# A change to a kernel

A Trainium2 kernel in raw Bass. Each change is traced through the code before it is run; then its result is given, and at the end why.

## The inputs

From the reference program:

~~~python
D_MODEL = 1024
BATCH = 1
SEQ = 512
DEPTH = 1
MLA_HEADS = 8
MLA_NOPE = 64
MLA_ROPE = 32
MLA_V = 64
MLA_QK = MLA_NOPE + MLA_ROPE
MLA_Q_RANK = 384
MLA_KV_RANK = 256
ROPE_THETA = 10000.0
NSA_HEADS = 8
NSA_KV_HEADS = 2
NSA_GROUP = NSA_HEADS // NSA_KV_HEADS
NSA_HEAD_DIM = 64
N_BRANCH = 3
CMP_BLOCK = 32
CMP_STRIDE = 16
CMP_HIDDEN = 128
SEL_BLOCK = 64
SEL_TOP_N = 16
WINDOW = 512
FORCE_SCORE = 1e4
REL_BUCKETS = 32
REL_MAX_DIST = 128
D_FF = 4 * D_MODEL
Q_BLOCK = 128
SEL_Q_BLOCK = 64
EPS = 1e-6
MLA_OUT = MLA_HEADS * MLA_V
NSA_OUT = NSA_HEADS * NSA_HEAD_DIM
MIX_WIDTH = MLA_OUT + NSA_OUT
IN_SPLIT_SIZES = (MLA_Q_RANK, MLA_KV_RANK, MLA_ROPE, NSA_HEADS * NSA_HEAD_DIM,
                  2 * N_BRANCH * NSA_KV_HEADS * NSA_HEAD_DIM, N_BRANCH * NSA_HEADS)
D_IN = sum(IN_SPLIT_SIZES)
kernel_name = "hymba_mla_nsa_hybrid_block"
_drawn_inputs = setup_inputs
def setup_inputs(seed: int = 0) -> dict:
    key = jax.random.key(seed)
    ks = jax.random.split(key, 21)
    L = DEPTH
    def nrm(k, shape, scale):
        return jax.random.normal(k, shape, jnp.float32) * scale
    def gain(k, shape):
        return 1.0 + 0.01 * jax.random.normal(k, shape, jnp.float32)
    return {
        "x": nrm(ks[0], (BATCH, SEQ, D_MODEL), 1.0),
        "ln1_g": gain(ks[1], (L, D_MODEL)),
        "w_in": nrm(ks[2], (L, D_MODEL, D_IN), D_MODEL ** -0.5),
        "mla_cq_norm_g": gain(ks[3], (L, MLA_Q_RANK)),
        "mla_ckv_norm_g": gain(ks[4], (L, MLA_KV_RANK)),
        "mla_w_uq": nrm(ks[5], (L, MLA_Q_RANK, MLA_HEADS * MLA_QK), MLA_Q_RANK ** -0.5),
        "mla_w_ukv": nrm(ks[6], (L, MLA_KV_RANK, MLA_HEADS * (MLA_NOPE + MLA_V)), MLA_KV_RANK ** -0.5),
        "mla_q_gain": gain(ks[7], (L, MLA_QK)),
        "mla_k_gain": gain(ks[8], (L, MLA_QK)),
        "nsa_q_gain": gain(ks[9], (L, NSA_HEAD_DIM)),
        "nsa_k_gain": gain(ks[10], (L, N_BRANCH, NSA_HEAD_DIM)),
        "nsa_cmp_pe": nrm(ks[11], (L, 2, CMP_BLOCK, NSA_HEAD_DIM), 0.1),
        "nsa_cmp_w1": nrm(ks[12], (L, 2, CMP_BLOCK * NSA_HEAD_DIM, CMP_HIDDEN), (CMP_BLOCK * NSA_HEAD_DIM) ** -0.5),
        "nsa_cmp_w2": nrm(ks[13], (L, 2, CMP_HIDDEN, NSA_HEAD_DIM), CMP_HIDDEN ** -0.5),
        "rel_bias": nrm(ks[14], (REL_BUCKETS, NSA_HEADS), 0.5),
        "grp_norm_mla": gain(ks[15], (L, MLA_OUT)),
        "grp_norm_nsa": gain(ks[16], (L, NSA_OUT)),
        "w_o": nrm(ks[17], (L, MIX_WIDTH, D_MODEL), MIX_WIDTH ** -0.5),
        "ln2_g": gain(ks[18], (L, D_MODEL)),
        "w_up": nrm(ks[19], (L, D_MODEL, D_FF), D_MODEL ** -0.5),
        "w_down": nrm(ks[20], (L, D_FF, D_MODEL), D_FF ** -0.5),
    }
def setup_inputs(seed=0):
    import zlib
    import numpy as np
    out = dict(_drawn_inputs(seed))
    spreads = {}
    factors = {'ln1_g': 4.749,
     'mla_cq_norm_g': 8.0,
     'mla_ckv_norm_g': 7.623,
     'mla_q_gain': 8.0,
     'mla_k_gain': 8.0,
     'nsa_q_gain': 8.0,
     'nsa_k_gain': 8.0,
     'grp_norm_mla': 8.0,
     'grp_norm_nsa': 8.0,
     'ln2_g': 7.643}
    for name, (base, spread) in spreads.items():
        noise = np.random.default_rng([zlib.crc32(name.encode()), seed]).standard_normal(out[name].shape)
        drawn = base * np.exp(spread * noise) if base else spread * noise
        out[name] = __import__('jax').numpy.asarray(drawn.astype(out[name].dtype))
    for name, factor in factors.items():
        out[name] = (out[name] * factor).astype(out[name].dtype)
    return out
~~~

## The kernel

This version passes the check below. Parts that the changes do not touch are left out, as marked.

~~~python
from contextlib import ExitStack
import concourse.bass as bass
import numpy as np
from concourse import mybir
F32 = mybir.dt.float32
F32R = mybir.dt.float32r
ALU = mybir.AluOpType
ACT = mybir.ActivationFunctionType
AX = mybir.AxisListType
P = 128
D_MODEL, SEQ, D_FF = 1024, 512, 4096
NT = SEQ // P
KD = D_MODEL // P
HEADS = 8
NOPE, ROPE, QK, VD = 64, 32, 96, 64
Q_RANK, KV_RANK = 384, 256
# ... lines 17 to 25 left out
IN_BLOCKS = {
    "cq": [(0, Q_RANK)],
    "ckv": [(Q_RANK, KV_RANK + ROPE)],
    "nq": [(Q_RANK + KV_RANK + ROPE, HEADS * HD)],
# ... lines 30 to 35 left out
def weight_pieces():
    out = []
    def add(what, count, width, split=True, first=0):
        out.extend((what, i, width, split) for i in range(first, count))
# ... lines 40 to 42 left out
    add("nq", 2, 2 * BLOCK_COLS["nq"])
    add("ukv", KV_RANK // P, HEADS * (NOPE + VD))
    add("nq", 4, 2 * BLOCK_COLS["nq"], first=2)
# ... lines 46 to 64 left out
class Signal:
    def __init__(self, nc, ctx, name, known, step=1):
        self.sem = ctx.enter_context(nc.semaphore(name))
        self.name, self.known, self.step, self.count = name, known, step, 0
    def mark(self, key=0):
        self.count += self.step
        self.known[self.name, key] = self.count
        return self.sem, self.step
    def at(self, key=0):
        return self.sem, self.known.get((self.name, key), self.step)
UNITS = [("mla", t, h) for t in range(NT) for h in range(HEADS)]
N_MLA = len(UNITS)
for _b, _t in (("sel", 3), ("win", 3), ("sel", 2), ("win", 2), ("cmp", 3), ("sel", 1), ("cmp", 2), ("win", 1), ("cmp", 1),
               ("sel", 0), ("win", 0), ("cmp", 0)):
    UNITS += [(_b, _t, h) for h in range(1 if _b == "cmp" else HEADS)]
OUTS = list(dict.fromkeys(u[0:2] for u in UNITS))
QK_ROWS = [(b, t) for b in ("uq", "ukv") for t in range(NT)]
TURN_AT = {4: QK_ROWS[-2], 8: QK_ROWS[-1]}
HEADS_AT = {1: QK_ROWS[-2], 5: QK_ROWS[-1]}
# ... lines 84 to 86 left out
WO_UNITS = [28, 28, 29, 29, 31, 31, 32, 32, 32, 33, 33, 34, 36, 37, 38, 41, 46, 47, 49, 52, 54, 56, 56, 57, 64, 68, 70, 72]
WO_AT = {}
for _n, _u in enumerate(WO_UNITS):
    WO_AT.setdefault(_u, []).append((*WO_JOBS[_n // 2], _n % 2))
LN2_AT = {3: (56, 60, 62), 2: (62, 68, 69)}
STARTED = 3
WO_LAST = {0: NT - 1, 1: 0}
WO_SPLIT = {0: 17 - N_MLA, 1: 27 - N_MLA, 2: 30 - N_MLA, 3: 20, 4: 29, 5: 38, 6: 40, 7: 42}
ROWS = [(b, t) for b in ("nkv", "cmp") for t in range(NT)]
def unit_of(row, piece_):
    return 2 + (4 * row + piece_) * 27 // 32
ROW_END = [unit_of(r, 3) for r in range(len(ROWS))]
NORM_AT = {ROW_END[0]: ("nkv", 0), ROW_END[1]: ("nkv", 1), 9: ("nq", 3), ROW_END[2]: ("nkv", 2), ROW_END[3]: ("nkv", 3),
           16: ("nq", 2), 19: ("nq", 1), 22: ("nq", 0)}
NORMS = list(NORM_AT.values())
# ... lines 102 to 115 stand in the diff
DENSE += [("nkv", t) for t in range(NT)] + [("cmp", t) for t in range(NT)]
DENSE += [("wo", *job) for job in WO_JOBS]
for _h in range(2):
    DENSE += [("up", _h, f) for f in range(UP_HALF)]
    DENSE += [("down", _h, c, i) for c in range(2) for i in range(UP_HALF // 2)]
def last_user(piece):
    what, i, _, _ = PIECES[piece]
    if what in ("uq", "ukv"):
        return (what, NT - 1, 1)
    if what == "wo":
        return ("wo", i // 4, WO_LAST[i // 4], i // 2 % 2)
    if what[0] == "up":
        return (*what, i)
    if what[0] == "down":
        return (*what, i)
# ... lines 131 to 135 left out
for _m, _n in enumerate(SPLITS[RING:]):
# ... lines 137 to 140 left out
    if _what == "wo":
        SPLIT_AT_UNIT.setdefault(N_MLA + WO_SPLIT[PIECES[_n][1]], []).append(_n)
    elif _g == ("wo", 0, NT - 1, 1):
        SPLIT_AT_UNIT.setdefault(N_MLA + 58, []).append(_n)
# ... lines 145 to 151 left out
def out_of(n):
    return OUTS.index(UNITS[n][0:2])
# ... lines 154 to 161 left out
def build(nc, a, out, known):
    with ExitStack() as ctx:
        base = (nc.sbuf_base + 63) // 64 * 64
        top = [base]
        def place(name, cols, dt=F32, at=None, parts=P):
            off = top[0] if at is None else at
            if at is None:
                top[0] += cols * 4
            assert off + cols * 4 <= nc.sbuf_usable_end, (name, off)
            return nc.alloc_sbuf_tensor_at(name, [parts, cols], dt, offset=off)[:, :]
# ... lines 172 to 178 left out
        w_lo = place("w_lo", RING * 1024, F32R).rearrange("p (s n) -> p s n", s=RING)
        act_hi = place("act_hi", KD * SEQ, F32R).rearrange("p (k s) -> p k s", k=KD)
        act_lo = place("act_lo", KD * SEQ, F32R).rearrange("p (k s) -> p k s", k=KD)
        r_mla = top[0]
        m_q = place("m_q", NT * HEADS * P).rearrange("p (t h s) -> p t h s", t=NT, h=HEADS)
        m_k = place("m_k", HEADS * SEQ).rearrange("p (h s) -> p h s", h=HEADS)
        m_v = place("m_v", NT * HEADS * VD).rearrange("p (t n) -> p t n", t=NT)
        n_q = place("n_q", 4 * SEQ).rearrange("p (r s) -> p r s", r=4)
        r_nk = top[0]
        n_k = place("n_k", 2 * SEQ).rearrange("p (b s) -> p b s", b=2)
        n_v = place("n_v", NT * 2 * P).rearrange("p (t b n) -> p t b n", t=NT, b=2)
        r_bias = top[0]
        bias = place("bias", HEADS * SEQ).rearrange("p (h s) -> p h s", h=HEADS)
        r_bias_c = top[0]
        bias_c = place("bias_c", NT * 2 * P).rearrange("p (t g n) -> p t g n", t=NT, g=2)
# ... lines 194 to 199 stand in the diff
        pt_far = place("pt_far", 4 * 512, at=base).rearrange("p (b n) -> p b n", b=4)
        ot_sum = place("ot_sum", P)
        raw_all = place("raw_row", 2 * 512)
        raw_row = raw_all.rearrange("p (b n) -> p b n", b=2)
        raw_cmp = raw_all.rearrange("p (t n) -> p t n", t=NT)
        square = place("square", 512)
        r_onsa = top[0]
        o_nsa = place("o_nsa", 2 * 512).rearrange("p (b n) -> p b n", b=2)
        r_mask = top[0] + 4 * CONST_AT["mask"][0]
        consts = place("consts", CONST_COLS)
        kr = place("kr", NT * ROPE).rearrange("p (t n) -> p t n", t=NT)
        gates = place("gates", NT * 24).rearrange("p (t n) -> p t n", t=NT)
        stats = place("stats", 385)
        tab_q = place("tab_q", NT * 128, at=r_onsa).rearrange("p (t n) -> p t n", t=NT)
        tab_k = place("tab_k", NT * 128, at=r_onsa + 2048).rearrange("p (t n) -> p t n", t=NT)
        ot_hi = [place(f"ot_hi{t}", 512, F32R, at=r_mla + 4096 * t).rearrange("p (c s) -> p c s", c=4) for t in range(NT)]
        ot_lo = [place(f"ot_lo{t}", 512, F32R, at=r_mla + 4096 * t + 2048).rearrange("p (c s) -> p c s", c=4) for t in range(NT)]
        gain_row = place("gain_row", D_MODEL, at=r_mla, parts=1)
        c_row = place("c_row", NT * (Q_RANK + KV_RANK), at=r_mla + 4096).rearrange("p (t n) -> p t n", t=NT)
        r_mk = r_mla + NT * HEADS * P * 4
# ... lines 220 to 228 left out
        qk_row = place("qk_row", 2 * HEADS * QK, at=base).rearrange("p (b n) -> p b n", b=2)
        qk_out = place("qk_out", HEADS * QK, at=base + 6144)
        qk_sq = place("qk_sq", HEADS * QK, at=base + 9216)
        rope_t = place("rope_t", HEADS * ROPE, at=base + 12288)
        nq_row = place("nq_row", 512, at=base + 13312)
# ... lines 234 to 243 left out
        q_pairs = {t: place(f"q_pairs{t}", HEADS * P, F32R, at=r).rearrange("p (h s) -> p h s", h=HEADS)
                   for t, r in ((3, base + 8192), (2, r_mv + 4096), (1, r_mv), (0, r_mv + 4096))}
        mix_row = place("mix_row", 2 * 512, at=r_mla).rearrange("p (b n) -> p b n", b=2)
        gate_t = place("gate_t", SEQ, at=r_bias_c, parts=24)
        z_buf = place("z_buf", 3 * 2 * 2 * N_CMP, at=r_mask).rearrange("p (a b n) -> p a b n", a=3, b=2)
        a_hi = place("a_hi", UP_HALF * SEQ, F32R, at=r_mla).rearrange("p (f s) -> p f s", f=UP_HALF)
        a_lo = place("a_lo", UP_HALF * SEQ, F32R, at=r_mla + UP_HALF * SEQ * 4).rearrange("p (f s) -> p f s", f=UP_HALF)
# ... lines 251 to 277 left out
        D, T, S, O = banks[0:2], banks[2:4], banks[4:6], banks[6:8]
# ... lines 279 to 289 left out
        dense_done, turned = signal("dense_done"), signal("turned")
        scores, mixed = signal("scores"), signal("mixed")
        pair_hi, pair_lo = signal("pair_hi"), signal("pair_lo")
        squares, copied, turn_hi = signal("squares"), signal("copied"), signal("turn_hi")
        probs, relu_done, a_hi_done = signal("probs"), signal("relu_done"), signal("a_hi_done")
        ot_copied, ot_rest, normed = signal("ot_copied"), signal("ot_rest"), signal("normed")
        act_pt, exp_small = signal("act_pt"), signal("exp_small")
        summed, scaled, turn_lo = signal("summed"), signal("scaled"), signal("turn_lo")
        lows, dve_pt, o_used = signal("lows"), signal("dve_pt"), signal("o_used")
# ... lines 299 to 305 left out
            return known.get(("bank", kind, key), 0)
        def raw_free(n):
            what, i, _, split = PIECES[n]
            if split:
                return lo_done.at(n)
            return turned.at(("hid", i // 2)) if i % 2 else taps_used.at(n)
        def used_by(n):
            what, i, _, _ = PIECES[n]
            last = {"uq": Q_RANK // P, "ukv": KV_RANK // P, "wo": 2}.get(what, 4)
            if what[0] == "up":
                return dense_done.at((*what, i))
            if what[0] == "down":
                return mixed.at((*what, NT - 1)) if i == UP_HALF // 2 - 1 else piece_used.at(n)
            if i % last < last - 1:
                return piece_used.at(n)
# ... lines 321 to 326 stand in the diff
            return pt_half[:, n % 4, :] if UNITS[n][1] < 2 else pt_far[:, n % 4, :]
        def pt_last(n):
            if n < N_MLA:
                return n - 4 if n >= 4 else None
            return n - 2 if n >= N_MLA + 2 else 2 * HEADS - 1
        def product_of(n):
            return mixed.at(n | 1 if n < N_MLA else n)
        def latent_bank(t):
            return (S + O)[t]
        def down_banks(half, c):
            return (D + T) if (half + c) % 2 == 0 else (S + O)
        def backwards(tiles):
            return tiles[:, :, ::-1]
        block = ctx.enter_context(nc.Block())
        @block.sync
        def _(sp):
# ... lines 343 to 345 left out
            for n, (what, i, width, split) in enumerate(PIECES):
# ... lines 347 to 351 left out
                if n == X_AGAIN:
                    sp.wait_ge(*scaled.at(("nq", 0)))
                    sp.wait_ge(*mixed.at(N_MLA - 1))
                    sp.wait_ge(*scores.at(UNITS.index(("win", NT - 1, HEADS - 1))))
# ... lines 356 to 368 left out
        def _(pool):
# ... lines 370 to 409 left out
            def rotate(name, t):
# ... lines 411 to 414 left out
                i = QK_ROWS.index((name, t))
                if i:
                    pool.wait_ge(*roped.at(QK_ROWS[i - 1]))
                pool.wait_ge(*scaled.at((name, t)))
# ... lines 419 to 424 left out
                pool.tensor_tensor(fin[:, :, NOPE:QK], fin[:, :, NOPE:QK], tmp, ALU.add).then_inc(*roped.mark((name, t)))
            pool.wait_ge(*dve_step.at("vec3"))
            pool.dma_start(vec_dram, bias_vec).then_inc(*vec_out.mark())
            head_rsqrt(*QK_ROWS[0])
            for i, key in enumerate(QK_ROWS[:-2]):
                head_rsqrt(*QK_ROWS[i + 1])
                rotate(*key)
            head_rsqrt(*QK_ROWS[-1])
            pool.wait_ge(*vec_out.at())
            pool.wait_ge(*dense_done.at(("ukv", NT - 1, 1)))
            pool.dma_start(bias, bass.AP(vec_dram.tensor, 0, [[1, P], [VEC, HEADS], [1, SEQ]])).then_inc(*bias_in.mark())
            def norm_rsqrt(key):
                j = NORMS.index(key) % 2
                n = 8 if key[0] == "nq" else 4
                pool.wait_ge(*summed.at(key))
# ... lines 440 to 446 stand in the diff
            def ot_rsqrt(t):
                pool.wait_ge(*dve_step.at(("ms", t)))
                pool.tensor_tensor(rs_mix[:, t:t + 1], ss_mix[:, t:t + 1], half_neg[:, 0:1], ALU.pow).then_inc(*rsqrt_done.mark(("mix", 0, t)))
            for n in range(N_MLA + 1):
                if n - 1 in HEADS_AT:
                    rotate(*HEADS_AT[n - 1])
                if n >= 1:
                    weigh(n - 1)
                if n - 2 in NORM_AT:
                    norm_rsqrt(NORM_AT[n - 2])
                if n in OT_RS:
                    ot_rsqrt(OT_RS[n])
            pool.wait_ge(*scores.at(N_MLA - 1))
            pool.memset(v_diag, 0.0)
            pool.memset(hid_v, 0.0)
# ... lines 462 to 487 left out
            for n, t in OT_RS.items():
                if n > N_MLA:
# ... lines 490 to 509 left out
        def _(act):
            act.dma_start(ident, a["consts"][:, 0:P]).then_inc(*ident_in.mark())
            def split_hi(n):
# ... lines 513 to 516 left out
                if PIECES[n][0] == "wo":
                    act.wait_ge(*consts_in.at())
                    for j, gain in enumerate(group_gains(n)):
                        ins = act.activation(w_hi[:, m % RING, 512 * j:512 * j + 512], raw[:, n % RAW, 512 * j:512 * j + 512], ACT.Copy, scale=gain)
# ... lines 521 to 592 left out
            def queries_out(t):
                act.wait_ge(*dense_done.at(("nq", t)))
                act.activation(n_q[:, :, t * P:(t + 1) * P], latent_bank(t).rearrange("p (r n) -> p r n", r=4),
                               ACT.Copy).then_inc(*copied.mark(("nq", t)))
            for i, (name, t) in enumerate(QK_ROWS):
# ... lines 598 to 603 left out
                if i >= 3:
                    for half in range(2):
                        turned_out(*QK_ROWS[i - 3], half)
                for c in range(2):
                    act.wait_ge(*dense_done.at((name, t, c)))
                    if i:
                        act.wait_ge(*summed.at(QK_ROWS[i - 1]))
                    act.activation(sq[:, 4 * c:4 * c + 4, :], src[c][:, :, 0:n], ACT.Square).then_inc(*squares.mark((name, t, c)))
                for c in range(2):
                    if i >= 2:
                        act.wait_ge(*roped.at(QK_ROWS[i - 2]))
                    if name == "ukv":
                        act.activation(m_v[:, t, 4 * c * VD:(4 * c + 4) * VD].rearrange("p (h n) -> p h n", h=4),
                                       src[c][:, :, NOPE:], ACT.Copy).then_inc(*copied.mark(("v", t, c)))
                    act.activation(row[:, 4 * c:4 * c + 4, 0:n], src[c][:, :, 0:n], ACT.Copy).then_inc(*copied.mark((name, t, c)))
                for m in ROW_SPLITS.get(i, ()):
                    split_hi(SPLITS[m])
                if i < 2:
                    latent_hi("ckv", 2 * i)
                    latent_hi("ckv", 2 * i + 1)
                if i > NT:
                    queries_out(i - NT - 1)
            for half in range(2):
                turned_out(*QK_ROWS[-3], half)
            queries_out(NT - 1)
            def exp_unit(n):
# ... lines 630 to 642 stand in the diff
                nk = 2 * P if kind == "cmp" else (t + 1) * P
                act.wait_ge(*turned.at(("p", n)))
                if pt_last(n) is not None:
                    act.wait_ge(*product_of(pt_last(n)))
                act.activation(pt_of(n)[:, 0:nk], TD[bank_of("T", ("p", n))][:, 0:nk], ACT.Copy).then_inc(*act_pt.mark(n))
            def compress_in(t):
                act.wait_ge(*dense_done.at(("cmp", t)))
                bank = D[bank_of("D", ("cmp", t))]
                act.wait_ge(*scaled.at(("nkv", NT - 2 + t // 2)))
                act.activation(raw_cmp[:, t, :], bank[:, 0:256], ACT.Copy).then_inc(*copied.mark(("raw", t)))
                act.activation(gates[:, t, :], bank[:, 256:280], ACT.Exp, scale=-1.0).then_inc(*copied.mark(("cmp", t)))
            def norm_in(key):
                b, t = key
                i = NORMS.index(key)
                if square_before(key):
                    act.wait_ge(*summed.at(square_before(key)))
                if b == "nq":
# ... lines 660 to 662 left out
                if t >= 2:
                    act.wait_ge(*scaled.at((b, t - 2)))
# ... lines 665 to 675 left out
                    act.wait_ge(*summed.at(square_before(("mix", 0, t))))
                act.activation(square, O[t % 2], ACT.Square).then_inc(*squares.mark(("mix", 0, t)))
            def pair_his(n):
                if n in PAIR_KEYS:
                    t = PAIR_KEYS[n]
                    cols = slice(t * P, (t + 1) * P)
                    act.wait_ge(*dense_done.at(("cmp", t)))
                    act.wait_ge(*dve_step.at(("turned", ("nkv", t))))
                    for g in range(2):
                        for half in range(2):
                            ins = act.activation(act_hi[64 * half:64 * half + 64, 4 + g:8:2, cols], n_k[64 * g:64 * g + 64, :, cols], ACT.Copy)
                    ins.then_inc(*pair_hi.mark(("k", t)))
                if n in PAIR_QUERIES:
                    t = PAIR_QUERIES[n]
                    dst = q_pairs[t]
# ... lines 691 to 697 stand in the diff
                    act.activation(dst[64:128, 4:8, :], n_q[64:128, :, t * P:(t + 1) * P], ACT.Copy).then_inc(*pair_hi.mark(("q", t)))
            def mla_step(n):
                if n in TURN_AT:
                    for half in range(2):
                        turned_out(*TURN_AT[n], half)
                if n - 1 in NORM_AT:
                    norm_in(NORM_AT[n - 1])
                if n - 1 in ROW_END[NT:]:
                    compress_in(ROW_END.index(n - 1) - NT)
                for m in UNIT_SPLITS.get(n, ()):
                    split_hi(SPLITS[m])
            def top_taps(t):
                act.wait_ge(*turned.at(("taps", t)))
                bank = TD[bank_of("T", ("taps", t))][:, 0:2 * P].rearrange("p (j s) -> p j s", j=2)
                for i in range(2):
                    act.activation(tap_planes[0:HD, 2 * i:2 * i + 2, t * P:(t + 1) * P], bank[HD * i:HD * i + HD, :, :],
                                   ACT.Copy).then_inc(*copied.mark(("taps", t, i)))
            def mix_square(g, t):
                i = MIXES.index((g, t))
                if i:
                    act.wait_ge(*squares.at(("mix", *MIXES[i - 1])))
                else:
                    act.wait_ge(*summed.at(SQUARE_USERS[-1]))
                act.activation(square, o_nsa[:, t % 2, :], ACT.Square, accum_out=ss_mix[:, g * NT + t:g * NT + t + 1]).then_inc(*squares.mark(("mix", g, t)))
            def ln_square(t):
                act.wait_ge(*x2_done.at((1, t, 1)))
                if t < NT - 1:
                    act.wait_ge(*squares.at(("ln2", t + 1)))
                act.activation(ln2_sq, x[:, t, :], ACT.Square, accum_out=ss_ln[:, t:t + 1]).then_inc(*squares.mark(("ln2", t)))
            def ln_his(t):
                for half in range(2):
# ... lines 729 to 735 stand in the diff
                u = n - N_MLA
                pair_his(n)
                if n < N_MLA:
                    mla_step(n)
                if n in OT_HI:
                    ot_out(OT_HI[n])
                if u in (1, 3, 5, 7):
                    top_taps(u // 2)
                if u in (15, 19):
                    kv = (u - 15) // 4
                    act.wait_ge(*dve_step.at(("z", kv)))
                    act.activation(z_buf[:, 1, kv, :], z_buf[:, 0, kv, :], ACT.Exp, scale=-1.0).then_inc(*exp_small.mark(kv))
                done = n - 5
                if done >= N_MLA and (done < last) and UNITS[done][0] == "cmp" and UNITS[done][1] > 0:
                    t = UNITS[done][1]
# ... lines 751 to 753 left out
                if done >= N_MLA and UNITS[done][0] == "cmp" and UNITS[done][1]:
                    t = UNITS[done][1]
# ... lines 756 to 786 left out
        def _(dve):
# ... lines 788 to 808 left out
            def ln1_rows(t):
                dve.wait_ge(*rsqrt_done.at(("ln1", t)))
                for half in range(2):
# ... lines 812 to 816 left out
                    dve.scalar_tensor_tensor(ln_row[:, t % 2, cols], x[:, t, cols], rs_ln[:, t:t + 1], D[half],
                                             ALU.mult, ALU.mult).then_inc(*scaled.mark(("ln1", t, half)))
            def ln2_rows(t):
# ... lines 820 to 822 left out
                dve.scalar_tensor_tensor(ln2_row[:, t % 2, :], x[:, t, :], rs_ln[:, t:t + 1], gain_ln2, ALU.mult, ALU.mult).then_inc(*scaled.mark(("ln2", t)))
# ... lines 824 to 838 left out
            def latent_row(name, t):
# ... lines 840 to 842 left out
                dve.scalar_tensor_tensor(c_row[:, t, lo:hi], c_row[:, t, lo:hi], rs_c[:, c:c + 1], gain_c[:, lo:hi],
                                         ALU.mult, ALU.mult).then_inc(*scaled.mark((name, t)))
# ... lines 845 to 882 left out
            def head_rows(name, t):
# ... lines 884 to 893 left out
                dve.tensor_tensor(row[:, :, 0:n], row[:, :, 0:n], rs.unsqueeze(2).to_broadcast([P, HEADS, n]),
                                  ALU.mult).then_inc(*scaled.mark((name, t)))
# ... lines 896 to 900 left out
                dve.wait_ge(*scaled.at((name, t)))
                dve.tensor_tensor(fin, row, tab[:, t, 0:QK].unsqueeze(1).to_broadcast([P, HEADS, QK]),
                                  ALU.mult).then_inc(*dve_step.mark(("gain", name, t)))
            head_sums(*QK_ROWS[0])
            for i, key in enumerate(QK_ROWS):
# ... lines 906 to 908 left out
                if i + 1 < len(QK_ROWS):
                    head_sums(*QK_ROWS[i + 1])
                for m in ROW_SPLITS.get(i + 1, ())[0:2]:
                    split_lo(SPLITS[m])
                if i + 2 < len(QK_ROWS):
# ... lines 914 to 916 left out
            def low_unit(n):
                kind, t, h = UNITS[n]
                b, nk = n % 2, (t + 1) * P
                bank = S[n % 2]
                dve.wait_ge(*scores.at(n))
                if n >= 2:
                    dve.wait_ge(*probs.at(n - 2))
                if kind == "cmp":
                    s = s_buf[:, b, 0:256]
# ... lines 926 to 937 left out
                other = const("mask")[:, SEQ - nk:] if kind == "mla" else bias[:, h, SEQ - nk:]
                dve.tensor_tensor_reduce(s_buf[:, b, 0:nk], bank[:, 0:nk], other, 1.0, LEAST, ALU.add, ALU.min,
                                         neg_max[:, m:m + 1]).then_inc(*lows.mark(n))
            def pt_out(n):
                kind, t, h = UNITS[n]
                nk = 2 * P if kind == "cmp" else (t + 1) * P
                dve.wait_ge(*turned.at(("p", n)))
                if pt_last(n) is not None:
                    dve.wait_ge(*product_of(pt_last(n)))
                dve.tensor_copy(pt_of(n)[:, 0:nk], TD[bank_of("T", ("p", n))][:, 0:nk]).then_inc(*dve_pt.mark(n))
            def out_row(kind, t):
# ... lines 949 to 951 left out
                n = max(i for i, u in enumerate(UNITS) if u[0] == kind and u[1] == t)
                dve.wait_ge(*probs.at(n))
# ... lines 954 to 980 left out
            def nsa_sum(key):
                j = NORMS.index(key) % 2
                n = 8 if key[0] == "nq" else 4
# ... lines 984 to 986 left out
            def nsa_row(key):
# ... lines 988 to 990 left out
                n = 8 if b == "nq" else 4
                rs = rs_row[:, 8 * j:8 * j + n]
                row = (nq_row if b == "nq" else raw_row[:, t % 2, 0:n * HD]).rearrange("p (h n) -> p h n", h=n)
                dve.wait_ge(*rsqrt_done.at(key))
                if b == "nq":
# ... lines 996 to 1004 left out
                else:
                    dve.wait_ge(*roped.at(QK_ROWS[-1]))
                if b == "nq" and t == NT - 1:
                    dve.wait_ge(*turned.at((*QK_ROWS[-1], 1)))
                fin = o_nsa[:, j, :]
                if b == "nq":
                    gain = const("g_nq").unsqueeze(1).unsqueeze(1).to_broadcast([P, 2, 4, HD])
                    dve.tensor_tensor(fin.rearrange("p (r g n) -> p g r n", r=4, g=2), row.rearrange("p (g r) n -> p g r n", g=2),
                                      gain, ALU.mult).then_inc(*scaled.mark(key))
                else:
                    gain = const("g_nk")[:, HD:3 * HD].rearrange("p (b n) -> p b n", b=2).unsqueeze(2).to_broadcast([P, 2, 2, HD])
                    dve.tensor_tensor(fin[:, 0:256].rearrange("p (b g n) -> p b g n", b=2, g=2), row.rearrange("p (b g) n -> p b g n", b=2),
                                      gain, ALU.mult).then_inc(*scaled.mark(key))
            def nsa_turned(key):
                b, t = key
                k = 4 if b == "nq" else 2
                dve.wait_ge(*turned.at(key))
                dst = (n_q if b == "nq" else n_k)[:, :, t * P:(t + 1) * P]
                src = TD[bank_of("T", key)][:, 0:k * P].rearrange("p (k s) -> p k s", k=k)
                dve.tensor_copy(dst, backwards(src) if b == "nq" else src).then_inc(*dve_step.mark(("turned", key)))
# ... lines 1025 to 1030 left out
            def pair_los(n):
# ... lines 1032 to 1041 left out
                if n - 1 in PAIR_QUERIES:
                    t = PAIR_QUERIES[n - 1]
# ... lines 1044 to 1063 left out
            def unit_den(n):
                d = UNITS[n][2] + 8 * (out_of(n) % 4)
                dve.wait_ge(*probs.at(n))
# ... lines 1067 to 1143 left out
                    if kv == 0:
                        dve.wait_ge(*pool_step.at("zeros"))
                        dve.tensor_tensor(hid_k.rearrange("p (g c) -> p g c", g=2)[:, :, 0:N_CMP], z, r, ALU.mult).then_inc(*dve_step.mark("hid_k"))
                    else:
                        dve.tensor_tensor(hid_v[:, :, 0:N_CMP], z, r, ALU.mult).then_inc(*dve_step.mark("hid_v"))
            def residual(g, t, c):
                dve.wait_ge(*dense_done.at(("wo", g, t, c)))
                xs = x[:, t, 512 * c:512 * c + 512]
                if g == 0:
                    dve.wait_ge(*x_back.at(NT - 1))
                    dve.wait_ge(*rsqrt_done.at(("mix", 0, t)))
                    dve.scalar_tensor_tensor(xs, D[bank_of("D", ("wo", g, t, c))], rs_mix[:, t:t + 1], xs,
                                             ALU.mult, ALU.add).then_inc(*x2_done.mark((g, t, c)))
                    return
                dve.wait_ge(*x2_done.at((0, t, c)))
# ... lines 1159 to 1165 stand in the diff
                if n < last:
                    low_unit(n)
                compress(n - N_MLA)
                pair_los(n)
                if n < N_MLA:
                    mla_step(n)
                if n >= 1 and n - 1 < N_MLA:
                    unit_den(n - 1)
                if n in OT_LO:
                    ot_low(OT_LO[n])
                if n in OT_MS:
                    ot_mean(OT_MS[n])
                if n - 1 >= N_MLA and n - 1 < last and UNITS[n - 1][0] == "cmp":
                    t, m = UNITS[n - 1][1], out_of(n - 1)
                    dve.wait_ge(*probs.at(n - 1))
                    dve.tensor_reduce(den[:, 8 * (m % 4):8 * (m % 4) + 8], p_buf[:, (n - 1) % 2, 0:256].rearrange("p (h c) -> p h c", h=HEADS),
                                      AX.X, ALU.add).then_inc(*dve_step.mark(("den", t)))
                done = n - 5
                if done >= N_MLA and done < last:
                    kind, t, h = UNITS[done]
# ... lines 1186 to 1189 left out
                for g, t, c, j in WO_AT.get(n - N_MLA, ()):
# ... lines 1191 to 1193 left out
                if done >= N_MLA and done < last and UNITS[done][0] == "cmp":
                    mix_lows(1, UNITS[done][1])
                for t in (3, 2):
                    if n - N_MLA == LN2_AT[t][1]:
                        dve.wait_ge(*gain2_in.at())
                        ln2_rows(t)
                    if n - N_MLA == LN2_AT[t][2]:
# ... lines 1201 to 1233 left out
        def _(pe):
# ... lines 1235 to 1256 left out
            def turn(key, tiles, freed_by, kind="T", step=P):
                bank = take(kind, key, freed_by)
                if kind == "D":
                    known["bank", "T", key] = 2 + known["bank", "D", key]
                for i, tile in enumerate(tiles):
                    k, m = tile.shape
                    ins = pe.transpose(bank[0:m, i * step:i * step + k], tile, ident[0:k, 0:k])
                ins.then_inc(*turned.mark(key))
            def turn_ln(name, t, kind="T"):
                rows_ = ln_row if name == "ln1" else ln2_row
                for half in range(2):
                    if name == "ln1":
                        pe.wait_ge(*scaled.at((name, t, half)))
                    elif half == 0:
                        pe.wait_ge(*scaled.at((name, t)))
                    turn((name, t, half), [rows_[:, t % 2, (4 * half + k) * P:(4 * half + k + 1) * P] for k in range(4)],
# ... lines 1273 to 1301 left out
            def turn_heads(name, t):
                pe.wait_ge(*roped.at((name, t)))
                for half in range(2):
                    turn((name, t, half), [qk_out[:, (4 * half + h) * QK:(4 * half + h + 1) * QK] for h in range(4)],
# ... lines 1306 to 1321 left out
            def turn_latent(name, t):
                lo, n = (0, 3) if name == "cq" else (Q_RANK, 2)
                pe.wait_ge(*scaled.at((name, t)))
                turn((name, t), [c_row[:, t, lo + k * P:lo + (k + 1) * P] for k in range(n)], (turn_lo, (name, t)))
# ... lines 1326 to 1334 left out
            for half in range(2):
                bank = take("D", ("gain", half), (scaled, ("ln1", NT - 1, half)))
# ... lines 1337 to 1363 left out
            def query_part(i, t):
                if i == 0:
                    pe.wait_ge(*copied.at(("ckv", t)))
                h, l = piece("nq", i)
# ... lines 1368 to 1371 left out
                if i == 3:
                    ins.then_inc(*dense_done.mark(("nq", t)))
                elif t == NT - 1:
                    used(ins, "nq", i)
            for i in range(len(QK_ROWS)):
                for c in range(2):
                    expand(*QK_ROWS[i], c)
# ... lines 1379 to 1383 left out
                if i >= 2:
                    turn_heads(*QK_ROWS[i - 2])
# ... lines 1386 to 1397 left out
            def score_unit(n):
                kind, t, h = UNITS[n]
                nk = (t + 1) * P
                bank = S[n % 2]
                if n >= 2:
                    pe.wait_ge(*(dve_step.at(("c0", UNITS[n - 2][1])) if UNITS[n - 2][0] == "cmp" else lows.at(n - 2)))
                if n - 2 - N_MLA in TAIL_READ:
                    pe.wait_ge(*dve_step.at(TAIL_READ[n - 2 - N_MLA]))
                compress_tail(n - N_MLA)
                if n < 2:
                    pe.wait_ge(*copied.at(("nq", n)))
                if kind == "mla":
                    if h % 4 == 0:
                        pe.wait_ge(*copied.at(("turned", ("ukv", t, h // 4))))
                    ins = pe.matmul(bank[:, 0:nk], m_q[0:QK, t, h, :], m_k[0:QK, h, 0:nk], start=True, stop=True)
                elif kind == "cmp":
                    by_row = bank[:, 0:2 * P].rearrange("p (g r c) -> p r g c", g=2, r=4)
                    for r in range(4):
                        ins = pe.matmul(by_row[:, r], n_q[:, r, t * P:(t + 1) * P], k_cmp, start=True, stop=True)
                else:
                    if kind == "sel" and h == 0:
                        pe.wait_ge(*pair_lo.at(("q", t)))
                        pe.wait_ge(*pair_lo.at(("k", t)))
                    at = 4 + 2 * int(kind == "win") + h // 4
                    pe.matmul(bank[:, 0:nk], q_pairs[t][:, h, :], act_hi[:, at, 0:nk], start=True, stop=False)
                    ins = pe.matmul(bank[:, 0:nk], q_pairs[t][:, h, :], act_lo[:, at, 0:nk], start=False, stop=True)
                ins.then_inc(*scores.mark(n))
            def turn_unit(n):
# ... lines 1426 to 1432 stand in the diff
                bank = O[m % 2]
                pe.wait_ge(*(act_pt if n % 2 == 0 else dve_pt).at(n))
                if h == 0 or kind == "cmp":
                    k2, t2 = OUTS[m - 2]
                    pe.wait_ge(*(dve_step.at(("ms", t2)) if k2 == "mla" else o_used.at((k2, t2)) if k2 == "sel" else dve_step.at(("o", k2, t2))))
                if kind == "cmp":
                    for g in range(2):
                        ins = pe.matmul(bank[:, 256 * g:256 * g + 256], pt_of(n)[:, g * P:(g + 1) * P], v_diag[:, g, :], start=True, stop=True)
                else:
                    for j in range(t + 1):
                        v = n_v[:, j, int(kind == "win"), HD * (h // 4):HD * (h // 4) + HD]
                        ins = pe.matmul(bank[:, 64 * h:64 * h + 64], pt_of(n)[:, j * P:(j + 1) * P], v, start=j == 0, stop=j == t)
                ins.then_inc(*mixed.mark(n))
            def mix_pair(n):
                _, t, h = UNITS[n]
                pe.wait_ge(*act_pt.at(n))
                pe.wait_ge(*dve_pt.at(n + 1))
                if h == 0:
                    pe.wait_ge(*(copied.at(("nq", 2 + t)) if t < 2 else dve_step.at(("ms", t - 2))))
                for j in range(t + 1):
                    for i in range(2):
                        ins = pe.matmul(O[t % 2][64 * i:64 * i + 64, P * (h // 2):P * (h // 2) + P], m_v[:, j, (h + i) * VD:(h + i + 1) * VD],
                                        pt_of(n + i)[:, j * P:(j + 1) * P], start=j == 0, stop=j == t)
                ins.then_inc(*mixed.mark(n + 1))
# ... lines 1457 to 1459 left out
            def turn_nsa(key):
                b, t = key
                pe.wait_ge(*scaled.at(key))
                turn(key, [o_nsa[:, NORMS.index(key) % 2, k * P:(k + 1) * P] for k in range(4 if b == "nq" else 2)], (dve_step, ("turned", key)))
            def turn_taps(t):
                turn(("taps", t), [raw_cmp[:, t, j * P:(j + 1) * P] for j in range(2)], (dve_step, ("taps", t, 1)), kind="D")
# ... lines 1466 to 1481 left out
            def turn_mix(g, t):
                pe.wait_ge(*(mixed_last.at() if (g, t) == (1, 0) else mix_done.at((g, t))))
                turn(("mix", g, t), [mix_row[:, MIXES.index((g, t)) % 2, k * P:(k + 1) * P] for k in range(4)],
                     (turn_lo, ("mix", g, t)), kind="D")
            def compress(u):
# ... lines 1487 to 1490 left out
                if u == 3:
                    pe.wait_ge(*dve_step.at(("g1", NT - 1)))
                    turn("gt", [gates[:, t, :] for t in range(NT)], (dve_step, "gt"), kind="D")
                if u == 5:
                    pe.wait_ge(*dve_step.at("gt"))
                    turn("gates", [gate_t[:, t * P:(t + 1) * P] for t in range(NT)], (dve_step, "gates"), kind="D", step=24)
                if u in (7, 8):
                    g = u - 7
                    pe.wait_ge(*biasc_in.at(HEADS - 1))
                    turn(("bc", g), [bias_ct[:, g, t * P:(t + 1) * P] for t in reversed(range(NT))], (dve_step, ("bc", g)), kind="D")
# ... lines 1501 to 1528 left out
                    pe.matmul(dst, h[:, ws], act_lo[:, k, cols], start=False, stop=False)
                    ins = pe.matmul(dst, l[:, ws], act_hi[:, k, cols], start=False, stop=k == KD - 1)
                return ins
            last = len(UNITS)
            for n in range(last + 10):
                if n == N_MLA:
                    pe.wait_ge(*dve_step.at(("turned", NORMS[-1])))
                if n < last:
                    if UNITS[n] == ("cmp", NT - 1, 0):
                        pe.wait_ge(*dve_step.at("k_cmp"))
                    score_unit(n)
                if n < N_MLA:
                    for r, key in enumerate(ROWS):
                        here = [i for i in range(4) if unit_of(r, i) == n]
                        if here:
                            project(*key, here)
# ... lines 1545 to 1555 stand in the diff
                if n in OT_SUM:
                    ot_squares(OT_SUM[n])
                if n - 9 >= N_MLA and n - 9 < last and UNITS[n - 9][0] == "cmp":
                    turn_mix(1, UNITS[n - 9][1])
                for job in WO_AT.get(n - N_MLA, ()):
                    project_out(*job)
                for t in (3, 2):
                    if n - N_MLA == LN2_AT[t][2]:
                        turn_ln("ln2", t, kind="D")
                if n == last + 6:
                    pe.wait_ge(*turn_lo.at(("ln2", 2, 1)))
                    up(0, 0, slice(2 * P, SEQ))
            turn_ln("ln2", 1)
            for c in range(2):
                for j in range(2):
# ... lines 1571 to 1625 left out
    return np.eye(P, dtype=np.float32), mask, rope.reshape(P, -1), onehot
# ... lines 1627 to 1673 left out
~~~

## The check

Each version is built for the chip and then run in the instruction-level simulator with its race detector on. The run must end, and the outputs must be finite and agree with the reference within bounds. A version can fail by a data race, a semaphore race, a deadlock, NaN or inf, wrong values, a read of memory that it has not written, or a refusal by the build. The simulator fills memory that was never written with NaN and refuses most reads of bytes that still belong to an earlier tile.

## Change 1, to the kernel above

~~~diff
--- before.py
+++ after.py
@@ -102,14 +102,14 @@
 NQ_BLOCKS = {0: [(0, 0), (0, 1)], 1: [(0, 2), (0, 3)], 2: [(1, 0)], 3: [(1, 1), (1, 2), (1, 3)]}
 for _t in range(NT):
     NQ_BLOCKS[4 + _t] = [(2, _t), (3, _t)]
-OT_HI, OT_LO, OT_SUM, OT_MS, OT_RS = ({HEADS * t + HEADS + d: t for t in range(NT)} for d in (4, 5, 7, 8, 9))
+OT_HI, OT_LO, OT_SUM, OT_MS, OT_RS = ({HEADS * t + HEADS + d: t for t in range(NT)} for d in (5, 6, 8, 9, 10))
 SQUARE_USERS = sorted([(n + 1, 0, key) for n, key in NORM_AT.items()] + [(n, 1, ("mix", 0, t)) for n, t in OT_HI.items()])
 SQUARE_USERS = [key for _, _, key in SQUARE_USERS]
 def square_before(key):
     i = SQUARE_USERS.index(key)
     return SQUARE_USERS[i - 1] if i else None
 PAIR_KEYS = {ROW_END[4 + t] + 1: t for t in range(NT)}
-PAIR_QUERIES = {25: 3, N_MLA + 13: 2, N_MLA + 23: 1, N_MLA + 46: 0}
+PAIR_QUERIES = {27: 3, N_MLA + 13: 2, N_MLA + 23: 1, N_MLA + 46: 0}
 DENSE = [("cq", t) for t in range(NT)] + [("ckv", t) for t in range(NT)]
 DENSE += [("uq", t, c) for t in range(NT) for c in range(2)]
 DENSE += [("ukv", t, c) for t in range(NT) for c in range(2)]
@@ -194,6 +194,9 @@
         r_work = top[0]
         s_buf = place("s_buf", 2 * 512).rearrange("p (b n) -> p b n", b=2)
         p_buf = place("p_buf", 2 * 512).rearrange("p (b n) -> p b n", b=2)
+        p_near = place("p_near", 2 * P, at=base + 15360).rearrange("p (b n) -> p b n", b=2)
+        p_mid = place("p_mid", 2 * 512, at=base + 8192).rearrange("p (b n) -> p b n", b=2)
+        p_far = place("p_far", 2 * 512, at=base + 12288).rearrange("p (b n) -> p b n", b=2)
         pt_all = place("pt_buf", 2 * 512)
         pt_buf = pt_all.rearrange("p (b n) -> p b n", b=2)
         pt_half = pt_all.rearrange("p (b n) -> p b n", b=4)
@@ -321,6 +324,12 @@
             return dense_done.at(last_user(n))
         def up_bank(half, f):
             return ((S + O) if half == 0 else (D + T))[f % 4]
+        def p_of(n):
+            if n < N_MLA and n % 4 >= 2:
+                return (p_near, p_mid, p_mid, p_far)[UNITS[n][1]][:, n % 4 - 2, :]
+            return p_buf[:, n % 2, :]
+        def p_last(n):
+            return n - 4 if n < N_MLA + 2 else n - 2
         def pt_of(n):
             if n >= N_MLA:
                 return pt_buf[:, n % 2, :]
@@ -440,7 +449,7 @@
                 rsqrt(key, rs_row[:, 8 * j:8 * j + n], ss_row[:, 8 * j:8 * j + n], HD)
             def weigh(n):
                 kind, t, h = UNITS[n]
-                p = p_buf[:, n % 2, 0:(t + 1) * P]
+                p = p_of(n)[:, 0:(t + 1) * P]
                 d = h + 8 * (out_of(n) % 4)
                 pool.wait_ge(*dve_step.at(("rden", n)))
                 pool.tensor_scalar(p, p, rden[:, d:d + 1], 1.0, ALU.mult, ALU.mult).then_inc(*normed.mark(n))
@@ -630,13 +639,17 @@
                 kind, t, h = UNITS[n]
                 nk = 2 * P if kind == "cmp" else (t + 1) * P
                 act.wait_ge(*lows.at(n))
-                if n >= 2:
-                    act.wait_ge(*turned.at(("p", n - 2)))
+                if n == 2 * HEADS - 6:
+                    act.wait_ge(*turned.at((*QK_ROWS[-1], 1)))
+                if n == N_MLA - 6:
+                    act.wait_ge(*scaled.at(("nq", 0)))
+                if p_last(n) >= 0:
+                    act.wait_ge(*turned.at(("p", p_last(n))))
                 if kind == "cmp":
-                    act.activation(p_buf[:, n % 2, 0:nk], s_buf[:, n % 2, 0:nk], ACT.Exp, scale=-1.0).then_inc(*probs.mark(n))
+                    act.activation(p_of(n)[:, 0:nk], s_buf[:, n % 2, 0:nk], ACT.Exp, scale=-1.0).then_inc(*probs.mark(n))
                 else:
                     m, d = (h + 8 * out_of(n)) % 16, h + 8 * (out_of(n) % 4)
-                    act.activation(p_buf[:, n % 2, 0:nk], s_buf[:, n % 2, 0:nk], ACT.Exp, scale=-1.0,
+                    act.activation(p_of(n)[:, 0:nk], s_buf[:, n % 2, 0:nk], ACT.Exp, scale=-1.0,
                                    bias=neg_max[:, m:m + 1], accum_out=den[:, d:d + 1]).then_inc(*probs.mark(n))
             def pt_out(n):
                 kind, t, h = UNITS[n]
@@ -691,7 +704,7 @@
                     if n >= N_MLA:
                         act.wait_ge(*(scores.at(UNITS.index(("win", 2, HEADS - 1))) if t == 0 else mixed.at(N_MLA - 1)))
                     else:
-                        act.wait_ge(*turned.at((*QK_ROWS[-1], 1)))
+                        act.wait_ge(*turned.at(("p", 3 * HEADS - 1)))
                     act.wait_ge(*dve_step.at(("turned", ("nq", t))))
                     act.activation(dst[0:64, 0:4, :], n_q[0:64, :, t * P:(t + 1) * P], ACT.Copy)
                     act.activation(dst[0:64, 4:8, :], n_q[64:128, :, t * P:(t + 1) * P], ACT.Copy)
@@ -729,7 +742,9 @@
                     to_hi(("ln2", t, half), act_hi[:, 4 * half:4 * half + 4, t * P:(t + 1) * P], 4, P)
             last = len(UNITS)
             for n in range(last + 6):
-                if n - 3 >= 0 and n - 3 < last and (n - 3) % 2 == 0:
+                if n - 4 >= 0 and n - 4 < N_MLA and (n - 4) % 2 == 0:
+                    pt_out(n - 4)
+                if n - 3 >= N_MLA and n - 3 < last and (n - 3) % 2 == 0:
                     pt_out(n - 3)
                 if n - 1 >= 0 and n - 1 < last:
                     exp_unit(n - 1)
@@ -1159,7 +1174,9 @@
                 dve.tensor_tensor(xs, D[bank_of("D", ("wo", g, t, c))], xs, ALU.add).then_inc(*x2_done.mark((g, t, c)))
             last = len(UNITS)
             for n in range(last + 9):
-                if n - 3 >= 0 and n - 3 < last and (n - 3) % 2 == 1:
+                if n - 4 >= 0 and n - 4 < N_MLA and (n - 4) % 2 == 1:
+                    pt_out(n - 4)
+                if n - 3 >= N_MLA and n - 3 < last and (n - 3) % 2 == 1:
                     pt_out(n - 3)
                 if n == N_MLA:
                     dve.wait_ge(*bias_in.at())
@@ -1426,7 +1443,7 @@
                 kind, t, h = UNITS[n]
                 pe.wait_ge(*(normed if kind == "mla" else probs).at(n))
                 count = 2 if kind == "cmp" else t + 1
-                turn(("p", n), [p_buf[:, n % 2, j * P:(j + 1) * P] for j in range(count)], (act_pt if n % 2 == 0 else dve_pt, n))
+                turn(("p", n), [p_of(n)[:, j * P:(j + 1) * P] for j in range(count)], (act_pt if n % 2 == 0 else dve_pt, n))
             def mix_unit(n):
                 kind, t, h = UNITS[n]
                 m = out_of(n)
@@ -1545,11 +1562,13 @@
                 if n in TURN_AT:
                     turn_heads(*TURN_AT[n])
                 compress(n - N_MLA)
-                if n - 4 >= 0 and n - 4 < N_MLA and (n - 4) % 2:
-                    mix_pair(n - 5)
+                if n - 5 >= 0 and n - 5 < N_MLA and (n - 5) % 2:
+                    mix_pair(n - 6)
                 if n - 4 >= N_MLA and n - 4 < last:
                     mix_unit(n - 4)
-                if n - 2 >= 0 and n - 2 < last:
+                if n - 3 >= 0 and n - 3 < N_MLA:
+                    turn_unit(n - 3)
+                if n - 2 >= N_MLA and n - 2 < last:
                     turn_unit(n - 2)
                 if n - 4 in NORM_AT:
                     turn_nsa(NORM_AT[n - 4])
~~~

### Trace

1. Hunks in order.
 - `OT_HI … OT_RS`: offsets 4,5,7,8,9 become 5,6,8,9,10. `PAIR_QUERIES` key 25 becomes 27.
 - Placements at `base`: `p_near` +15360..16384, `p_mid` +8192..12288, `p_far` +12288..16384.
 - `p_of`, `p_last`: P-tile choice and its previous user.
 - Pool `weigh`: uses `p_of`.
 - ACT `exp_unit`: two guards (n = 10, n = 26), and `turned` of `p_last(n)`.
 - ACT `pair_his`: wait becomes `turned.at(("p", 23))`.
 - ACT and DVE loops: MLA `pt_out` moves from n-3 to n-4.
 - PE: `turn_unit` reads `p_of`; MLA `mix_pair` and `turn_unit` come one trip later.

2. Shapes. `p_near` is 2x128 and serves t = 0, where nk = 128. `p_mid` serves t = 1, 2 with nk at most 384 of 512. `p_far` serves t = 3 with nk = 512. `n % 4 - 2` is 0 or 1. Transpose slices end at (t+1)*128, exactly what exp wrote. All are SBUF fp32, legal for ACT, Pool and PE. The overlays leave `top` unchanged.

3. Does `p_last` name the true previous user? For n < 32, n % 4 < 2 picks `p_buf[n % 2]`, so 0,4,…,28 share slot 0 and 1,5,…,29 slot 1. Units 2, 6 share `p_near[0]`; 10, 14, 18, 22 share `p_mid[0]`; 26, 30 share `p_far[0]`. Distance is 4 throughout. Units 32, 33 return to `p_buf` after 28, 29: `n < N_MLA + 2` gives n-4. Unit 34 gives 32. Units 0..3 have a negative value and no earlier user. The in-place `weigh(n)` lies between probs and `turned` of unit n through `normed`, so `turned` covers it.

4. `p_near` at +15360. Printed neighbours: `nq_row` is 2048 bytes from +13312, ending at +15360; `rope_t` ends at 13312. No overlap. `p_far[1]` (14336..16384) covers `p_near`, whose last user is unit 7; exp(26) waits `turned(p,22)`, later on the same PE counter. Lines 172-178 and 234-243 may place more at `base`; they are left out.

5. `p_mid` against `qk_out` (6144..9216) and `qk_sq` (9216..12288). First writer is exp(10), as `2 * HEADS - 6` = 10. It waits `turned.at((*QK_ROWS[-1], 1))`, the PE's last read of `qk_out`; that transpose waited on `roped`, behind the DVE gain, sums and squares. Is there a cycle? PE makes that turn at trip 8 (`TURN_AT`), while exp(10) is ACT trip 11. None.

6. `p_far` against `rope_t` and `nq_row`. The last printed `nq_row` user is norm ("nq",0), `NORM_AT` 22; its final read marks `scaled(("nq",0))`, and exp(26) waits for exactly that. Could the wait hang? PE trip 26 runs `turn_nsa`, which waits for the same value, before scores(27). DVE must therefore reach it before low_unit(27), so before unit_den(26) needs exp(26). No cycle.

7. `q_pairs[3]` is +8192..12288, the same bytes as `p_mid`. The last `p_mid` tiles are 22 and 23. ACT trip 27 waits `turned(p,23)`, which PE issues at trip 26; PE turns 22 first. The removed wait for `QK_ROWS[-1]` is implied by this later count. `pair_los` reads n-1 in the table, so trip 28, and the consumer at n = 32 waits `pair_lo`.

8. The reload `X_AGAIN`. If it overwrites `base`, is `p_far` finished? It waits `mixed.at(31)`; `mix_pair(30)` waits `dve_pt(31)`, which waits `turned(p,31)`, the last read of `p_far`. Ordered.

9. Pipeline trips.
 - First: PE 3 turns p0; ACT 4 copies it; PE 4 turns p1; DVE 5 copies it; PE 6 runs `mix_pair(0)`.
 - Middle: `pt_out(16)` at ACT 20 waits mixed(13), issued at PE 18.
 - End: PE 34 turns 31, then 32; PE 36 does `mix_pair(30)`, then `mix_unit(32)`. ACT 34 copies 30, ACT 35 copies 32; DVE 35 copies 31, DVE 36 copies 33. Each unit appears once.
 - `pt_last(32)` = 15 is the last `pt_half` unit; `pt_far` is separate.

10. T banks at PE 4, assuming two rotate: heads half 1 reuses p0's bank, freed by `pt_out(0)` at ACT 4's head; p1 needs half 0, freed by `turned_out` in ACT 4's `mla_step`. Before that stands exp(3), needing lows(3) and no turn. At PE 8, half 1 needs act_pt(4) at ACT 8's head, waiting mixed(1) from PE 6; p5 needs `turned_out` after exp(7), which needs turned(p,3) from PE 6. Neither closes a cycle. In steady state the turn and its copy both moved one trip, so the lag is as before.

11. The O chain. `mix_pair(6)` issues at PE 12, `OT_HI` for t=0 is ACT 13, `OT_MS` DVE 17. `mix_pair(16)` at PE 22 waits ms(0); `mix_pair(24)` at PE 30 waits ms(1), DVE 25. `mix_unit(32)` at PE 36 waits ms(2), DVE 33; `mix_unit(40)` at PE 44 waits ms(3), DVE 41. Pool's loop covers `OT_RS` 18 and 26, up to trip 32; 34 and 42 satisfy `n > N_MLA`. None is lost.

12. `SQUARE_USERS`: norm keys 5,8,10,12,15,17,20,23; mix keys 12,20,28,36 become 13,21,29,37. The sorted order is the same, so each square writer waits for the same predecessor. Where `summed` for mix is marked is left out. A mark in `ot_low` would fall at DVE 14, ahead of ACT 15's norm, with unit_den(13) needing only exp(13) at ACT 14.

13. `ot_squares` bodies and bank are left out. Trips 16, 24, 32, 40 replace 15, 23, 31, 39. If D is used, the first two keep their place among projections (starts 15, 18, 22, 25). At 40, `compress(8)` turns ("bc",1) before it instead of after. `take` carries a freed-by wait, so the order of reuse is followed; a cycle cannot be excluded, yet nothing printed forms one.

14. Looser exp: `s_buf` reuse is still held by `low_unit`'s wait on probs(n-2), and exp(n) still waits lows(n). The `den` and `neg_max` slots recur only after at least 16 units.

15. Weighing: no fault follows from the printed lines. The riskiest new access is exp(26) into `p_far` over `nq_row`, closed by `act.wait_ge(*scaled.at(("nq", 0)))`; next are exp(10), and `q_pairs[3]` over `p_mid`, closed by `turned.at(("p", 3 * HEADS - 1))`. Residual risk is an unseen overlay at `base` or the D-bank order near trip 40. The forecast is a pass.

Verdict before the run: it passes the check (chance of passing: 82 in 100).

### Result

The version passed the check. It also gave the right result on a Trainium2 chip.

## Why change 1 passed

A near version failed with a data race:

~~~text
RaceCondition: Single-core race (core 0)
READ(m_q_55) without proper synchronization with prior op WRITE(p_far_65) which is Activation instruction #196, but this READ is only synchronized with Activation instructions through #195.
Prior Instruction I-1110 : ACT Activation wait:S[turned]>=61 out=[dt.float32@p_far_65_set:[[1024, 128], [1, 384]], dt.float32@stats_75_set+98:[[385, 128], [1, 1]]] in=[dt.float32@s_buf_63_set:[[1024, 128], [1, 384]], dt.float32@stats_75_set+66:[[385, 128], [1, 1]], -1, 0] func=ActivationFunctionType.Exp  update:S[probs]++1
[cut]
~~~

From that version to this one:

~~~diff
--- before.py
+++ after.py
@@ -110,5 +110,5 @@
     return SQUARE_USERS[i - 1] if i else None
 PAIR_KEYS = {ROW_END[4 + t] + 1: t for t in range(NT)}
-PAIR_QUERIES = {25: 3, N_MLA + 13: 2, N_MLA + 23: 1, N_MLA + 46: 0}
+PAIR_QUERIES = {27: 3, N_MLA + 13: 2, N_MLA + 23: 1, N_MLA + 46: 0}
 DENSE = [("cq", t) for t in range(NT)] + [("ckv", t) for t in range(NT)]
 DENSE += [("uq", t, c) for t in range(NT) for c in range(2)]
@@ -195,5 +195,7 @@
         s_buf = place("s_buf", 2 * 512).rearrange("p (b n) -> p b n", b=2)
         p_buf = place("p_buf", 2 * 512).rearrange("p (b n) -> p b n", b=2)
-        p_far = place("p_far", 2 * 512, at=r_mla + 12288).rearrange("p (b n) -> p b n", b=2)
+        p_near = place("p_near", 2 * P, at=base + 15360).rearrange("p (b n) -> p b n", b=2)
+        p_mid = place("p_mid", 2 * 512, at=base + 8192).rearrange("p (b n) -> p b n", b=2)
+        p_far = place("p_far", 2 * 512, at=base + 12288).rearrange("p (b n) -> p b n", b=2)
         pt_all = place("pt_buf", 2 * 512)
         pt_buf = pt_all.rearrange("p (b n) -> p b n", b=2)
@@ -325,5 +327,5 @@
         def p_of(n):
             if n < N_MLA and n % 4 >= 2:
-                return p_far[:, n % 4 - 2, :]
+                return (p_near, p_mid, p_mid, p_far)[UNITS[n][1]][:, n % 4 - 2, :]
             return p_buf[:, n % 2, :]
         def p_last(n):
@@ -638,4 +640,8 @@
                 nk = 2 * P if kind == "cmp" else (t + 1) * P
                 act.wait_ge(*lows.at(n))
+                if n == 2 * HEADS - 6:
+                    act.wait_ge(*turned.at((*QK_ROWS[-1], 1)))
+                if n == N_MLA - 6:
+                    act.wait_ge(*scaled.at(("nq", 0)))
                 if p_last(n) >= 0:
                     act.wait_ge(*turned.at(("p", p_last(n))))
@@ -699,5 +705,5 @@
                         act.wait_ge(*(scores.at(UNITS.index(("win", 2, HEADS - 1))) if t == 0 else mixed.at(N_MLA - 1)))
                     else:
-                        act.wait_ge(*turned.at((*QK_ROWS[-1], 1)))
+                        act.wait_ge(*turned.at(("p", 3 * HEADS - 1)))
                     act.wait_ge(*dve_step.at(("turned", ("nq", t))))
                     act.activation(dst[0:64, 0:4, :], n_q[0:64, :, t * P:(t + 1) * P], ACT.Copy)
~~~

The new P tiles must lie only on bytes whose earlier owner is finished, and whose next owner waits. The rule that decides it comes from the code's placements.

In the near version, `p_far` at `r_mla + 12288` took 4096 bytes. `m_q` starts at `r_mla`, with 4096 bytes per row tile, so `p_far` lay exactly on `m_q[:, 3, …]`. The queries for units 24 to 31 were still live there. The message names a write of 384 columns to `p_far`, hence a row tile 2 unit, and a read of `m_q`. The pair is likely exp(22) and score(24). PE issues that score before it has waited for anything after exp(22). Ordering the two would still have left overwritten queries (not run).

This version has three tiles above `base`, clear of `m_q`, and `p_of` picks one by row tile. The tightest spots there have waits. exp(10) waits `turned.at((*QK_ROWS[-1], 1))` before `p_mid` covers `qk_out`. exp(26) waits `scaled.at(("nq", 0))` before `p_far` covers `nq_row`. `q_pairs[3]` shares the bytes of `p_mid`; its copy now runs at trip 27 after `turned.at(("p", 3 * HEADS - 1))`.

The trace in hindsight. The forecast was right. Steps 5 to 7 decided it: each matched a new tile with the earlier or later owner of its bytes and found the wait.

Step 14 is false where it says the `den` and `neg_max` slots "recur only after at least 16 units". `neg_max` uses `(h + 8 * out_of(n)) % 16`; ("win", 2) is output 7 and starts at unit 56, and ("sel", 1) is output 9 and starts at unit 65, so a slot recurs after 9. For the MLA units that the change loosens, 16 holds.

Steps 4, 12 and 13 rested on left-out lines: other overlays at `base`, the `summed` mark, and the D banks near trip 40. The pass settles all three for the simulator.

To carry over. When a new tile is laid over existing bytes to add buffering, list the live range of each owner of those bytes, and find a wait for the last earlier read and for the next owner's first write.
